# A change to a kernel

A Trainium2 kernel in Tile. Each change is traced through the code before it is run; then its result is given, and at the end why.

## The inputs

From the reference program:

~~~python
D_MODEL = 2048
BATCH = 1
SEQ = 512
DEPTH = 1
DEC_BATCH = 8
DEC_SEQ = 8
PAST_LEN = 512
PAGE_SIZE = 128
RET_HEADS = 4
RET_DK = 256
RET_DV = 256
RET_WIDTH = RET_HEADS * RET_DV
RET_CHUNK = 128
NSA_HEADS = 16
NSA_KV = 4
NSA_REP = NSA_HEADS // NSA_KV
HEAD_DIM = 64
NSA_WIDTH = NSA_HEADS * HEAD_DIM
CMP_LEN = 32
CMP_STRIDE = 16
CMP_HIDDEN = 256
SEL_BLK = 64
SEL_TOPK = 16
WINDOW = 512
WIN_QBLK = 128
SEL_QBLK = 32
SCALE = HEAD_DIM ** -0.5
D_MIX = RET_WIDTH + NSA_WIDTH
SPLITS = (RET_HEADS * RET_DK, RET_HEADS * RET_DK, RET_WIDTH, RET_WIDTH, NSA_WIDTH, 6 * NSA_KV * HEAD_DIM, 3 * NSA_HEADS)
D_IN = sum(SPLITS)
D_FF = 5632
CONV_W = 3
EPS = 1e-6
kernel_name = 'retnet_nsa_hymba_convffn_step'
_drawn_inputs = setup_inputs
def setup_inputs(seed: int = 0) -> dict:
    key = jax.random.key(seed)
    ks = iter(jax.random.split(key, 32))
    def nrm(shape, scale):
        return jax.random.normal(next(ks), shape, jnp.float32) * scale
    n_pages = PAST_LEN // PAGE_SIZE
    n_used = DEC_BATCH * n_pages
    n_pool = n_used + max(1, n_used // 4)
    win_buf = min(WINDOW, PAST_LEN)
    L = DEPTH
    return {
        'x_prompt': nrm((BATCH, SEQ, D_MODEL), 1.0),
        'x_sample': nrm((DEC_BATCH, DEC_SEQ, D_MODEL), 1.0),
        'cache_kv': nrm((L, n_pool, PAGE_SIZE, 4, NSA_KV, HEAD_DIM), 1.0),
        'cache_win': nrm((L, DEC_BATCH, win_buf, 2, NSA_KV, HEAD_DIM), 1.0),
        'state_ret': nrm((L, DEC_BATCH, RET_HEADS, RET_DK, RET_DV), 0.5),
        'state_conv': nrm((L, DEC_BATCH, CONV_W - 1, 2 * D_FF), 1.0),
        'page_table': jax.random.permutation(next(ks), n_pool)[:n_used].reshape(DEC_BATCH, n_pages).astype(jnp.int32),
        'g_attn': 1.0 + nrm((L, D_MODEL), 0.1),
        'w_in': nrm((L, D_MODEL, D_IN), D_MODEL ** -0.5),
        'q_norm': 1.0 + nrm((L, HEAD_DIM), 0.1),
        'k_norm_cmp': 1.0 + nrm((L, HEAD_DIM), 0.1),
        'k_norm_slc': 1.0 + nrm((L, HEAD_DIM), 0.1),
        'k_norm_win': 1.0 + nrm((L, HEAD_DIM), 0.1),
        'cmp_pe': nrm((L, 2, CMP_LEN, HEAD_DIM), 0.5),
        'cmp_w1': nrm((L, 2, CMP_LEN, HEAD_DIM, CMP_HIDDEN), (CMP_LEN * HEAD_DIM) ** -0.5),
        'cmp_b1': nrm((L, 2, CMP_HIDDEN), 0.01),
        'cmp_w2': nrm((L, 2, CMP_HIDDEN, HEAD_DIM), CMP_HIDDEN ** -0.5),
        'cmp_b2': nrm((L, 2, HEAD_DIM), 0.01),
        'ret_gn': 1.0 + nrm((L, RET_HEADS, RET_DV), 0.1),
        'w_out': nrm((L, D_MIX, D_MODEL), D_MIX ** -0.5),
        'g_ffn': 1.0 + nrm((L, D_MODEL), 0.1),
        'w_up': nrm((L, D_MODEL, 2 * D_FF), D_MODEL ** -0.5),
        'conv_w': nrm((L, CONV_W, 2 * D_FF), CONV_W ** -0.5),
        'conv_b': nrm((L, 2 * D_FF), 0.01),
        'w_down': nrm((L, D_FF, D_MODEL), D_FF ** -0.5),
    }
def setup_inputs(seed=0):
    import zlib
    import numpy as np
    out = dict(_drawn_inputs(seed))
    spreads = {}
    factors = {'q_norm': 3.494, 'k_norm_cmp': 8.0, 'cmp_b1': 8.0, 'cmp_b2': 8.0, 'conv_b': 8.0}
    for name, (base, spread) in spreads.items():
        noise = np.random.default_rng([zlib.crc32(name.encode()), seed]).standard_normal(out[name].shape)
        drawn = base * np.exp(spread * noise) if base else spread * noise
        out[name] = __import__('jax').numpy.asarray(drawn.astype(out[name].dtype))
    for name, factor in factors.items():
        out[name] = (out[name] * factor).astype(out[name].dtype)
    return out
~~~

## The kernel

This version passes the check below. Parts that the changes do not touch are left out, as marked.

~~~python
from collections import deque
from contextlib import ExitStack
import numpy as np
import concourse.bass as bass
from concourse import mybir
from concourse.bass import ds
F32 = mybir.dt.float32
F32R = mybir.dt.float32r
I32 = mybir.dt.int32
AF = mybir.ActivationFunctionType
ALU = mybir.AluOpType
AX = mybir.AxisListType
PSUM = bass.MemoryType.PSUM
DRAM = bass.MemoryType.DRAM
NT = 576
NP = 512
HB = 288
# ... lines 18 to 22 left out
PSB = {"fa": 4, "zp": 2}
# ... lines 24 to 26 left out
class Stream:
# ... lines 28 to 41 left out
    def add(self, key, ap, shape, sub):
        if key not in self.raws:
            self.raws[key] = (ap, shape)
            self.raw_order.append(key)
        self.chunks.append((key, sub))
        self.last_use[key] = len(self.chunks) - 1
        return len(self.chunks) - 1
# ... lines 49 to 51 left out
        t = self.k.wpool.tile([128] + list(shape), F32, name="raw", tag="raw", bufs=self.raw_bufs)
# ... lines 53 to 67 left out
        src = sub(self.raw_tiles[key])
# ... lines 69 to 90 left out
    def get(self, j):
        if j >= self.prepped:
            self.prep_to(j + 1)
        if j >= self.split:
            self._lo()
        return self.parts.pop(j)
# ... lines 97 to 101 left out
class Clock:
    def __init__(self):
        self.at = {"pe": 0.0, "dve": 0.0, "act": 0.0, "pool": 0.0, "sync": 0.0}
# ... lines 105 to 107 left out
    def issue(self, eng, outs, ins, cost, dma=0.0):
# ... lines 109 to 111 left out
        for x in ins:
            t = max(t, self.written.get(x, -1e9) + 180)
        for x in outs:
            t = max(t, self.read.get(x, -1e9) + 180)
        self.at[eng] = t + cost
# ... lines 117 to 119 left out
        for x in ins:
            self.read[x] = max(self.read.get(x, 0.0), end)
# ... lines 122 to 136 left out
    def ready(self, *tiles):
        return max([self.written.get(t.tensor.name, 0.0) for t in tiles], default=0.0)
# ... lines 139 to 186 left out
class ActCost:
    def __init__(self):
        self.table = None
    def __call__(self, f, a, kw):
        fn = a[2] if len(a) > 2 else kw.get("func")
        c = 1.0 * _n(a[0]) + (110 if kw.get("accum_out") is not None else 10)
# ... lines 193 to 205 left out
class Pool:
    def __init__(self, pool, clock, bufs):
        self.pool, self.clock, self.bufs, self.rings = pool, clock, bufs, {}
    def tile(self, shape, dtype, name, tag=None, bufs=None):
        kw = {} if bufs is None else {"bufs": bufs}
        t = self.pool.tile(shape, dtype, name=name, **({} if tag is None else {"tag": tag}), **kw)
        ring = self.rings.setdefault(tag or name, deque())
        ring.append(t.tensor.name)
        if len(ring) > (bufs or self.bufs):
            old, c = ring.popleft(), self.clock
            c.read[t.tensor.name] = max(c.read.get(old, 0.0), c.written.get(old, 0.0))
        return t
class Thread:
    def __init__(self, gen, time, last):
        self.gen, self.time, self.last, self.eng, self.done = gen, time, last, "pe", False
class Kern:
    def __init__(self, tc, a):
# ... lines 223 to 227 left out
        self.slots = {}
        self.held = set()
    def pool(self, es, name, bufs=1, **kw):
# ... lines 231 to 239 left out
        while not all(t.done for t in ths):
            yield WAIT
    def step(self, th):
        k = self.clock
        while True:
# ... lines 245 to 269 left out
            elif isinstance(d, tuple):
# ... lines 271 to 315 left out
    def split_ps(self, hi, lo, src, p):
        self.held.add(p.tensor.name)
        return self.spawn(self._split(hi, lo, src, p), first=True)
    def split_sb(self, hi, lo, src):
        return self.spawn(self._split(hi, lo, src), first=True)
    def _split(self, hi, lo, src, p=None):
# ... lines 322 to 338 left out
    def ps(self, tag):
        if tag == "zp":
            t = self.psum.tile([128, 1024], F32, name=tag, tag=tag, bufs=PSB[tag])
            self.slots.setdefault(tag, deque(maxlen=PSB[tag])).append(t.tensor.name)
            return t
        i = min(range(PSB[tag]), key=lambda i: self.bank_free(tag, i))
        t = self.psum.tile([128, 512], F32, name=tag, tag=f"{tag}{i}", bufs=1)
        self.slots[tag, i] = t.tensor.name
        return t
    def bank_free(self, tag, i):
        s = self.slots.get((tag, i))
        if s is None:
            return i - 10.0
        if s in self.held:
            return 1e18
        return max(self.clock.read.get(s, 0.0), self.clock.written.get(s, 0.0))
    def slot_free(self, tag):
        if tag == "fa":
            return min(self.bank_free(tag, i) for i in range(PSB[tag]))
        s = self.slots.get(tag, ())
        if len(s) < PSB[tag]:
            return 0.0
        return max(self.clock.read.get(s[0], 0.0), self.clock.written.get(s[0], 0.0))
    def want(self, tag, hold=False):
# ... lines 363 to 366 left out
        if hold:
            self.held.add(t.tensor.name)
        return t
    def done(self, t):
        self.held.discard(t.tensor.name)
    def zp(self):
        free = self.slot_free("zp")
        t = self.ps("zp")
        self.clock.read[t.tensor.name] = free
        return t
    @staticmethod
    def halves(ps):
        return ps.rearrange("p (a b) -> p a b", a=2)[:, :, :HB]
# ... lines 380 to 384 left out
    def gemm(self, tiles, on_kt=None, before=None, ahead=None):
        outs = [self.zp() for _ in tiles]
        nq = len(tiles[0][0])
        for q in range(nq):
            parts = [self.st.get(t[0][q]) for t in tiles]
            for i in range(4):
                if before:
                    before(tiles[0][2][4 * q + i])
                for t, o, (hi, lo) in zip(tiles, outs, parts):
# ... lines 394 to 402 left out
                    for n, (w, x, m) in enumerate(passes):
                        for h in range(2):
                            self.mm(o[:m, 512 * h:512 * h + HB], w[:, i, :m], x[:, HB * h:HB * h + HB],
# ... lines 406 to 460 left out
        p = self.ps("fa")
# ... lines 462 to 464 left out
        p = self.ps("fa")
# ... lines 466 to 492 left out
    def x_tile(self, kt):
# ... lines 494 to 496 left out
        p = self.ps("fa")
        for t in range(4):
            self.tr(p[:, 128 * t:128 * t + 128], x[:, t, 128 * i:128 * i + 128])
        if i == 0:
            if self.px:
                self.done(self.px)
            self.px = self.ps("fa")
            self.held.add(self.px.tensor.name)
# ... lines 505 to 522 left out
        src, o = (x[:, t], self.ss[:, t, b:b + 1]) if t < 4 else (d, self.ssd[:, b:b + 1])
# ... lines 524 to 536 left out
    def x_rstd(self, r):
        p = self.ps("fa")
        for t in range(4):
            self.tr(p[:, 128 * t:128 * t + 128], r[:, t:t + 1].to_broadcast([128, 128]))
        self.act(self.rstd[:, :NP], p)
        pd = self.ps("fa")
        self.tr(pd[:, :64], r[:64, 4:5].to_broadcast([64, 128]))
        self.act(self.rstd[:, NP:], pd[:, :64])
# ... lines 545 to 549 left out
    def ev(self, ps, M=128, scale=None):
        z = self.z()
        r = self.h2(self.rstd[:M])
# ... lines 553 to 558 left out
    def gates_done(self, ps):
# ... lines 560 to 564 left out
        tt(z[:48], z[:48], self.rstd[:48], ALU.mult)
# ... lines 566 to 633 left out
    def kv_done(self, kind, gp, ps):
# ... lines 635 to 643 left out
        elif kind in ("k_cmp", "v_cmp"):
# ... lines 645 to 892 left out
    def att_group(self, pool, st, g, dc, blk):
# ... lines 894 to 896 left out
        def load(kind, n):
# ... lines 898 to 901 left out
            elif kind == "q":
# ... lines 903 to 914 left out
        for i, (kind, n) in enumerate(items):
# ... lines 916 to 926 left out
            elif kind == "q":
# ... lines 928 to 1053 left out
    def att_values(self, pool, st, g, r, half, spans, P, m, ths):
# ... lines 1055 to 1118 left out
        if all(st.get((("mix", g, i), "n")) == 4 for i in range(2)):
# ... lines 1120 to 1232 left out
        add = lambda c0, c1, col: self.nc.vector.tensor_tensor_reduce(
            out=P[:, pc + c0:pc + c1], in0=p[:, c0:c1], in1=bias[:, pc + c0:pc + c1], scale=1.0,
            scalar=-3e38, op0=ALU.add, op1=ALU.max, accum_out=m[:, col:col + 1])
# ... lines 1236 to 1442 left out
        of = pool.tile([128, 2, NP], F32, name="of", tag="of")
# ... lines 1444 to 1621 left out
    def xload(self, ot, pool, tags):
        if ot < 16:
            x = pool.tile([128, NT], F32, name="xr", tag=tags[ot % 2])
            self.nc.sync.dma_start(out=x, in_=self.xT[ot])
            return x
    def part_done(self, ot, ps, x):
        h = self.z("hx")
        self.nc.vector.tensor_tensor(self.h2(h), self.halves(ps), self.h2(x), ALU.add)
        self.nc.gpsimd.dma_start(out=self.xT[ot], in_=h)
    def out_done(self, ot, ps, x):
        nc = self.nc
        i = ot % 8
        h = x
        nc.vector.tensor_tensor(self.h2(h), self.halves(ps), self.h2(x), ALU.add)
        nc.gpsimd.dma_start(out=self.xT[ot], in_=h)
        X = self.z("X")
        nc.vector.scalar_tensor_tensor(X, h, self.vec[:, 16 + ot:17 + ot], self.rstd, op0=ALU.mult, op1=ALU.mult)
# ... lines 1639 to 1644 left out
        first, second = X[:, :HB], X[:, HB:]
        parts = {}
        if ot < 8:
            t = self.z("T12")
            self.sub(t[:, :HB], second, first)
            parts = {"B11": first, "T1": t[:, :HB]}
            self.halfway = X, t
        else:
            X0, t = self.halfway
            u = self.z("T34")
            self.sub(t[:, HB:], second, t[:, :HB])
            self.sub(u[:, HB:], first, t[:, HB:])
            self.sub(u[:, :HB], second, X0[:, HB:])
            parts = {"B21": first, "T4": u[:, HB:], "T2": t[:, HB:], "B22": second, "T3": u[:, :HB]}
            if ot == 15:
                parts = {n: parts[n] for n in ("T4", "B21", "T2", "T3", "B22")}
                square()
        for n, src in parts.items():
            self.act(self.B[n][0][i // 4][:, i % 4], src)
        def rest():
# ... lines 1665 to 1667 left out
            if ot < 15:
                square()
        self.rest = rest
    def second_norm(self):
        def use(i, r):
            c, r = (slice(NP, NT), r[:, 64:128]) if i else (slice(0, NP), r)
            self.nc.vector.tensor_copy(self.rstd[:, c], r)
        yield from self.norms([self.ssq], NT, self.ones, 2048, use, self.xroot)
    def ffn_consts(self):
        nc, a = self.nc, self.a
        pool = self.fpool
        self.cw = pool.tile([128, 4, 88], F32, name="cw", tag="cw")
        for j in range(4):
# ... lines 1681 to 1686 left out
            nc.vector.tensor_copy(self.cw[:, j], p[:, :88])
            yield 0
        self.prev = pool.tile([128, 88, 16], F32, name="prev", tag="prev")
        src = self.rows_by_tile.rearrange("f r p -> (f r) p")
        for i in range(11):
# ... lines 1692 to 1696 left out
            nc.vector.tensor_copy(self.prev[:, 8 * i:8 * i + 8].rearrange("p a b -> p (a b)"), p[:, :128])
            yield 0
    PRODUCTS = {"P1": ("A11", "B11", 0), "P6": ("S2", "T2", 1), "P5": ("S1", "T1", 2), "P7": ("S3", "T3", 1),
                "P2": ("A12", "B21", 0), "P3": ("S4", "B22", 2), "P4": ("A22", "T4", 1)}
    ORDER = ("P1", "P6", "P5", "P7", "P2", "P3", "P4")
    ORDER0 = ("P1", "P4", "P2", "P5", "P6", "P3", "P7")
    PLACES = {"A22": (0, 8), "A12": (2,), "A21": (4, 10), "S2": (6,)}
# ... lines 1704 to 1706 left out
        src = self.w_up[1024 * k:1024 * k + 1024, c:c + 128].rearrange("(k p) c -> p k c", p=128)
        if name == "A11":
            t = self.wpool.tile([128, 8, 128], F32, name="raw", tag="raw", bufs=2)
# ... lines 1710 to 1718 left out
    def wsum(self, f, name):
        w = self.W
        out, x, y, op = {"S1": ("A21", "A21", "A22", ALU.add), "S2": (None, "S1", "A11", ALU.subtract),
                         "S3": ("A11", "A22", "S2", ALU.subtract), "S4": ("S2", "A12", "S2", ALU.subtract)}[name]
# ... lines 1723 to 1729 left out
        for src in self.W[f, self.PRODUCTS[self.sequence(f)[i]][0]]:
# ... lines 1731 to 1734 left out
        for n, (hi, src) in enumerate(self.parts):
# ... lines 1736 to 1749 left out
    def bank(self, b):
        return self.Z[b][:, :HB]
    def u_part(self, s, half, src):
        tt = self.nc.vector.tensor_tensor
        U, r = self.U[s], self.rstd
        if half == 0:
            tt(U[:, 2:2 + HB], src, r[:, :HB], ALU.mult)
        else:
            n = NP - HB
            tt(U[:, 2 + HB:2 + NP], src[:, :n], r[:, HB:NP], ALU.mult)
# ... lines 1760 to 1762 left out
    def u_prev(self, f, s):
        d = self.U[s][:, NP + 2:FW].rearrange("p (b i) -> p b i", i=10)
        self.nc.gpsimd.tensor_copy(d[:, :, 0:2], self.prev[:, 44 * s + f].rearrange("p (b r) -> p b r", b=8))
    def copies(self, f, i):
        p = self.sequence(f)[i]
        if p == "P1":
            z = self.z("su")
            self.s1, self.u2 = z[:, :HB], z[:, HB:]
            self.s = self.s1
            self.act(self.s1, self.bank(0))
        elif p == "P4" and f == 0:
            z = self.z("s4")
            self.s, self.p4 = z[:, :HB], z[:, HB:]
            self.act(self.p4, self.bank(1))
        elif p == "P5" and f == 0:
            self.c5 = self.z("c5")[:, :HB]
            self.act(self.c5, self.bank(2))
    def evict(self, f, i):
# ... lines 1781 to 1784 left out
        elif p == "P6":
            tt(self.u2, self.bank(1), self.s, ALU.add)
        elif p == "P7":
            u3 = self.z("u3")[:, :HB]
# ... lines 1789 to 1796 left out
        elif p == "P2":
            self.u_part(0, 0, self.bank(0))
            self.u_prev(f, 0)
        elif p == "P3":
            tt(self.u2, self.bank(2), self.u2, ALU.add)
            self.u_part(0, 1, self.u2)
        elif p == "P4":
            tt(self.s1, self.bank(1), self.s1, ALU.add)
            self.u_part(1, 0, self.s1)
    def tap(self, f, s):
        U, c, w = self.U[s], 44 * s + f, self.cw
        self.act(self.C[s], U[:, 2:FW], AF.Identity, scale=w[:, 2, c:c + 1], bias=w[:, 3, c:c + 1])
    def taps(self, f, s):
        t, U, c, w = self.C[s], self.U[s], 44 * s + f, self.cw
        for j in range(2):
            self.nc.vector.scalar_tensor_tensor(t, U[:, j:j + FW - 2], w[:, j, c:c + 1], t, op0=ALU.mult, op1=ALU.add)
    def gate(self, f):
        nc = self.nc
        A, B = self.C
        g = self.z("g")
        nc.vector.tensor_tensor(g[:, :NP], A[:, :NP], B[:, :NP], ALU.mult)
        d = lambda t: bass.AP(tensor=t.tensor, offset=t[:, NP + 2:NP + 3].offset, ap=[t.ap[0], [10, 8], [1, 8]])
        nc.vector.tensor_tensor(g[:, NP:NT].rearrange("p (b t) -> p b t", b=8), d(A), d(B), ALU.mult)
        nc.gpsimd.dma_start(out=self.gd[:, f], in_=g)
    def keep_tail(self, f, s):
        U = self.U[s]
        if f % 7 == 0:
            self.cst[s] = self.fpool.tile([128, 18, 7], F32, name="cst", tag=f"cst{s}", bufs=1)
        tail = bass.AP(tensor=U.tensor, offset=U[:, NP:NP + 1].offset, ap=[U.ap[0], [10, 9], [1, 2]])
        self.nc.gpsimd.tensor_copy(self.cst[s][:, :, f % 7].rearrange("p (k r) -> p k r", r=2), tail)
    def convolve(self, f, i):
        if f < 0:
            return
        if i == 0:
            self.tap(f, 0)
        elif i == 1:
            self.tap(f, 1)
            self.taps(f, 0)
            for s in range(2):
                self.keep_tail(f, s)
            if f % 7 == 6 or f == 43:
                for s in range(2):
                    self.spawn(self.tails(f, s))
        elif i == 2:
            self.act(self.C[0], self.C[0], AF.Silu)
        elif i == 3:
            self.taps(f, 1)
        elif i == 4:
            self.gate(f)
    LATE = {0: ((0, "S1"),), 1: ((0, "S2"),), 2: ((0, "S3"),), 3: ((0, "S4"),), 5: ((1, "S1"),), 6: ((1, "S2"),)}
    SUMS = {0: ((0, "S3"),), 2: ((0, "S4"),), 5: ((1, "S1"),), 6: ((1, "S2"),)}
    LOADS = {1: ("A11",), 2: ("A21", "A22"), 4: ("A12",)}
    def before_slot(self, f, i):
        parts = self.parts
        after = (f, i - 1) if i else (f - 1, 6)
# ... lines 1852 to 1854 left out
        elif i == 6:
            self.st.prep_to(2)
        if after[0] >= 0:
            self.copies(*after)
            if i == 4 or i == 0:
                self.evict(*after)
        if n[0] < 44:
            self.second_parts()
        if after[0] >= 0 and i not in (0, 4):
            self.evict(*after)
        self.convolve(f - 1, i)
        for df, name in (self.SUMS if f else self.LATE).get(i, ()):
            if f + df < 44:
                self.wsum(f + df, name)
        if f < 43:
            for name in self.LOADS.get(i, ()):
                self.weights(f + 1, name)
        elif i in (1, 4):
            self.st.load()
        return parts
    def tails(self, f, s):
        nc, a = self.nc, self.a
        n = f % 7 + 1
        yield self.cst[s]
        p = yield from self.want("fa", hold=True)
        self.tr(p[:126, :128], self.cst[s].rearrange("p k j -> p (k j)"))
        t = self.z("ct")[:126, :128]
        yield "act", p
        self.act(t, p[:126, :128])
        self.done(p)
        d = self.dram(f"ct{f}{s}", (126, 128))
        nc.gpsimd.dma_start(out=d, in_=t)
        cols = slice((44 * s + f - n + 1) * 128, (44 * s + f + 1) * 128)
        d = d.rearrange("(k j) p -> k j p", j=7)[:, :n]
        for rows, dst in ((slice(0, 2), a["conv_prompt"][0, 0]),
                          (slice(2, 18), a["conv_sample"][0].rearrange("b r c -> (b r) c"))):
            nc.gpsimd.dma_start(out=dst[:, cols].rearrange("k (j p) -> k j p", p=128), in_=d[rows])
    def operand(self, name, n, half):
        return self.bpool.tile([128, 4, HB], F32R, name=name + n, tag=f"{name}{n}{half}")
    def load_first(self, h):
        hi, lo = [self.operand(("B11", "T2")[h], n, 0) for n in "hl"]
        x = lo.bitcast(F32)
        self.nc.sync.dma_start(out=x, in_=self.gd[:, 0:4, HB * h:HB * h + HB])
        self.gs.append((hi, lo))
        return [lambda: self.split(hi, lo, x)]
    def build(self, c):
        names = [name for _, name, _ in (self.PRODUCTS[p] for p in self.ORDER)]
        B = self.B = {name: [self.operand(name, n, c % 2) for n in "hl"] for name in names}
        x = {name: B[name][1].bitcast(F32) for name in names}
        k = 8 * c - 4
        for name, kt, h in (("B11", k, 0), ("T1", k, 1), ("B22", k + 4, 1), ("B21", k + 4, 0)):
            self.nc.sync.dma_start(out=x[name], in_=self.gd[:, kt:kt + 4, HB * h:HB * h + HB])
        first = lambda n, c, src: self.act(B[n][0][:, c], src)
        second = lambda n, c, src: self.sub(B[n][1][:, c], src, B[n][0].bitcast(F32)[:, c])
        todo, t = [], {}
        def temp(n, c, p, q):
            t[n] = self.z("t")[:, :2 * HB].rearrange("p (k c) -> p k c", k=2)
            self.sub(t[n], p, q)
            first(n, c, t[n])
        def steps(c):
            b11, b12, b21, b22 = [x[n][:, c] for n in ("B11", "T1", "B21", "B22")]
            yield lambda: temp("T3", c, b22, b12)
            yield lambda: (temp("T1", c, b12, b11), second("T3", c, t["T3"]))
            yield lambda: (temp("T2", c, b22, t["T1"]), second("T1", c, t["T1"]))
            yield lambda: (second("T2", c, t["T2"]), self.sub(t["T2"], b21, t["T2"]), first("T4", c, t["T2"]))
            yield lambda: second("T4", c, t["T2"])
        for c in (slice(0, 2), slice(2, 4)):
            todo += steps(c)
        al = slice(0, 4)
        todo[8:8] = [lambda: (first("B11", al, x["B11"]), first("B21", al, x["B21"]))]
        todo += [lambda: (second("B11", al, x["B11"]), first("B22", al, x["B22"])),
                 lambda: second("B21", al, x["B21"]), lambda: second("B22", al, x["B22"])]
        return todo, B
    def down_weights(self, n, part):
        if n >= 40:
            return
        r, c = 512 + 1024 * (n // 8), 256 * (n % 8) + 128 * part
        src = self.w_down[r:r + 1024, c:c + 128].rearrange("(k p) c -> p k c", p=128)
        if part == 0:
            t = self.wpool.tile([128, 8, 128], F32, name="raw", tag="raw", bufs=2)
            self.nc.sync.dma_start(out=t, in_=src)
            self.V[n, "A11"], self.V[n, "A12"] = t[:, :4], t[:, 4:]
        else:
# ... lines 1938 to 1943 stand in the diff
        if n >= 40:
            return
        v = self.V
        out, x, y, op = {"S1": ("A21", "A21", "A22", ALU.add), "S2": (None, "S1", "A11", ALU.subtract),
                         "S3": ("A11", "A22", "S2", ALU.subtract), "S4": ("S2", "A12", "S2", ALU.subtract)}[name]
        v[n, name] = v[n, out] if out else self.vblock(name.lower())
        self.nc.vector.tensor_tensor(v[n, name], v[n, x], v[n, y], op)
    def down_first(self, t):
        if t < 280:
            src = self.V[t // 7, self.PRODUCTS[self.ORDER[t % 7]][0]]
            hi = self.wpool.tile([128, 4, 128], F32R, name="whi", tag="whi", bufs=4)
            self.act(hi, src)
            self.vs[t] = hi, src
    def down_second(self, t):
        if t < 280:
            hi, src = self.vs[t]
            lo = self.wpool.tile([128, 4, 128], F32R, name="wlo", tag="wlo", bufs=4)
            self.sub(lo, src, hi.bitcast(F32))
            self.vs[t] = hi, lo
    def down_product(self, t, B):
        _, name, bank = self.PRODUCTS[self.ORDER[t % 7]]
        first = t % 7 < 3
        o = self.bank(bank)
        hi, lo = self.vs.pop(t)
        bhi, blo = B[name]
        for n, (w, x) in enumerate(((hi, bhi), (hi, blo), (lo, bhi))):
            for kt in range(4):
                self.mm(o, w[:, kt], x[:, kt], first and n == 0 and kt == 0, n == 2 and kt == 3, skip_group_check=True)
                if kt % 2:
                    self.pump()
    def down_evict(self, t):
        n, p = t // 7, self.ORDER[t % 7]
        c, j = n // 8, n % 8
        add = lambda out, x: self.nc.vector.tensor_tensor(out, x, out, ALU.add)
        Y = self.Y[j] if j < 7 else None
        bank = self.bank(self.PRODUCTS[p][2])
        a, b = [[self.hT[2 * j + m][:, HB * h:HB * h + HB] for h in range(2)] for m in range(2)]
        if p == "P1":
            if Y is None:
                for x in (a[1], b[1], b[0]):
                    add(x, bank)
            elif c == 0:
                self.act(Y, bank)
            else:
                add(Y, bank)
            return
        add({"P6": a[1], "P3": a[1], "P5": b[1], "P7": b[1], "P2": a[0], "P4": b[0]}[p], bank)
        if c == 4:
            if p in ("P6", "P5", "P2") and j < 7:
                add({"P6": a[1], "P5": b[1], "P2": b[0]}[p], Y)
            elif p in ("P3", "P4"):
                self.spawn(self.store_y(2 * j + (p == "P4")))
    def load_h(self, ot):
        t = self.hT[ot] = self.place(ot, name="hT")
        self.nc.sync.dma_start(out=t, in_=self.xT[ot])
    def store_y(self, ot):
        nc, a = self.nc, self.a
        h = self.hT[ot]
        p = yield from self.want("fa")
        for t in range(4):
            self.tr(p[:, 128 * t:128 * t + 128], h[:, 128 * t:128 * t + 128])
        yt = self.z("yt")[:, :512].rearrange("p (a b) -> p a b", a=4)
        self.act(yt, p.rearrange("p (a b) -> p a b", a=4))
        yield 0
        p = yield from self.want("fa")
        self.tr(p[:64, :128], h[:, NP:NT])
        yd = self.z("yd")[:64, :128]
        nc.vector.tensor_copy(yd, p[:64, :128])
        c = slice(128 * ot, 128 * ot + 128)
        nc.sync.dma_start(out=a["y_prompt"][0, :, c].rearrange("(t p) c -> p t c", p=128), in_=yt)
        nc.sync.dma_start(out=a["y_sample"].rearrange("b t d -> (b t) d")[:, c], in_=yd)
        yield 0
    def run(self):
        tc, nc, a = self.tc, self.nc, self.a
        with ExitStack() as es:
            pool = lambda n: self.pool(es, n)
            self.dpool = es.enter_context(tc.tile_pool(name="scr", bufs=1, space=DRAM))
            self.psum = es.enter_context(tc.tile_pool(name="ps", bufs=1, space=PSUM))
            self.cpool = pool("consts")
            self.wpool = pool("w")
# ... lines 2024 to 2056 left out
            self.rstd = self.cpool.tile([128, NT], F32, name="rstd")
            with ExitStack() as xs:
# ... lines 2059 to 2067 left out
                def before(kt):
# ... lines 2069 to 2076 left out
                    elif kt % 4 == 2:
# ... lines 2078 to 2105 left out
            for n, (p, ids) in enumerate(jobs):
# ... lines 2107 to 2114 left out
                elif p[0] == "gates":
                    self.add_post(self.gates_done(ps))
                elif p[0] == "q":
                    self.add_post(self.q_done(p[1], ps))
                else:
                    self.add_post(self.ret_done(p[1], *p[2], ps))
            x = [self.xload(ot, pp, ("cos", "sin")) for ot in range(2)]
            for ot in range(16):
                ps, = self.gemm([(outs[0][ot], 128, list(range(8, 16)), self.mixs)], before=self.mixed)
                self.part_done(ot, ps, x.pop(0))
                x.append(self.xload(ot + 2, pp, ("cos", "sin")))
            self.drain()
            mid.close()
            lower.close()
            self.finish(es, late, w_down)
    def background(self):
        yield from self.compress()
        yield from self.attend()
        yield from self.decode()
        yield from self.retention()
    def finish(self, es, outs, w_down):
        nc, a = self.nc, self.a
        self.fpool = self.pool(es, "ffn", side="right")
        self.bpool = self.pool(es, "big", side="right")
        self.spawn(self.ffn_consts())
        self.cst, self.ssq, self.W = [None, None], None, {}
        self.B = {name: [[self.operand(name, n, half) for half in range(2)] for n in "hl"]
                  for _, name, _ in self.PRODUCTS.values()}
        order = [o for i in range(8) for o in (i, i + 8)]
        def xload(n):
            if n < 16:
                x = self.z("xr")
                nc.sync.dma_start(out=x, in_=self.xT[order[n]])
                return x
        def free(kt):
            if kt == 0:
                self.weights(0, "A11")
                self.weights(0, "A22")
            elif kt in (1, 2):
                self.weights(0, ("A12", "A21")[kt - 1])
            elif kt == 6:
                self.U = [self.place(12 + s, (128, FW), "u") for s in range(2)]
                for U in self.U:
                    nc.gpsimd.memset(U[:, 0:2], 0.0)
            elif kt == 7:
                self.C = [self.place(14 + s, (128, FW - 2), "C") for s in range(2)]
                self.first_parts(0, 0)
                self.second_parts()
        def later(kt):
            if kt == 4 and self.rest:
                self.rest()
                self.rest = None
        x, self.rest = xload(0), None
        for n, ot in enumerate(order):
            last = n == 15
            ps, = self.gemm([(outs[ot], 128, list(range(8)), self.mixs)],
                            on_kt=lambda kt: (later(kt), last and free(kt)), before=self.mixed)
            nx = xload(n + 1)
            self.out_done(ot, ps, x)
            x = nx
        self.rest()
        norm = self.spawn(self.second_norm(), first=True)
        self.Z = [self.zp(), self.zp(), self.ps("fa")]
        self.held.add(self.Z[2].tensor.name)
        self.gs, self.hT = [], {}
        self.gd = self.dram("gd", (128, 44, NT))
        self.st = Stream(self, 2, 4)
        downs = self.add_down(w_down, 0)
        self.w_down = w_down
        win = a["win_sample"].rearrange("l b t k g d -> (l b) t (k g d)")
        todo = []
        for f in range(44):
            for i in range(7):
                if f == 0 and i == 3:
                    self.until(lambda: norm.done and not self.threads)
                parts = self.before_slot(f, i)
                if i > 3 and todo:
                    todo.pop(0)()
                self.product(f, i, parts)
                if f == 43 and i in (0, 1):
                    todo += self.load_first(i)
            if 2 <= f < 18:
                b, t = (f - 2) // 2, 252 * (f % 2)
                nc.gpsimd.dma_start(out=win[b, t:t + 252],
                                    in_=a["cache_win"][0, b, 8 + t:260 + t].rearrange("t k g d -> t (k g d)"))
# ... lines 2200 to 2207 stand in the diff
    def down(self, downs):
# ... lines 2209 to 2217 stand in the diff
            o = self.zp()
            for kt in range(4):
                for n, (w, x) in enumerate(((hi, 0), (lo, 0), (hi, 1))):
                    for h in range(2):
                        self.mm(o[:, 512 * h:512 * h + HB], w[:, kt], self.gs[h][x][:, kt],
                                kt == 0 and n == 0, kt == 3 and n == 2)
# ... lines 2224 to 2265 stand in the diff
        ids = []
        for o2 in range(8):
            ap = w[512 * c:512 * c + 512, 256 * o2:256 * o2 + 256].rearrange("(k p) c -> p k c", p=128)
            for s in range(2):
                ids.append(self.st.add(("down", c, o2), ap, (4, 256), lambda t, s=s: t[:, :, 128 * s:128 * s + 128]))
        return ids
def constants():
    f = np.float32
    c = {"c_ident": np.eye(128, dtype=f)}
    ls = np.arange(128, dtype=f) * (f(1) / f(127))
    ls[-1] = 1
    inv = f(1) / np.power(10000.0, ls.astype(np.float64)).astype(f)
    pos = np.concatenate([np.arange(NP), np.tile(NP + np.arange(8), 8)]).astype(f)
    ang = (pos[None] * inv[:, None]).astype(f).astype(np.float64)
    c["c_cos"], c["c_sin"] = np.cos(ang).astype(f), np.sin(ang).astype(f)
    q = np.arange(128)[:, None]
    d = q - (np.arange(512)[None] - 384)
    c["c_dist"] = np.where(d >= 0, d, 1e33).astype(f)
    n = np.arange(32)
    d = (128 * np.arange(4)[None, :, None] + q[:, :, None]) - (16 * n + 31)[None, None, :]
    c["c_distc"] = np.where((d >= 0) & (n < 31)[None, None, :], d, 1e33).astype(f)
    c["c_blk"] = (np.arange(128)[:, None] // 32 == np.arange(4)[None]).astype(f)
    slope = np.repeat(np.exp2(-8.0 * np.arange(1, 17) / 16).astype(f), 8)[:, None]
    t = np.tile(np.arange(8), 16)[:, None]
    pages, new = 512 + t - np.arange(512)[None], t - np.arange(8)[None]
    cm = 512 + t - (16 * n + 31)[None]
    b = lambda dist, ok: np.where(ok, -slope * dist.astype(f), f(-1e30)).astype(f)
    c["c_bdec"] = np.concatenate([b(pages, pages >= 0), b(new, new >= 0), b(cm, (cm >= 0) & (n < 31)[None]),
                                  b(new, new >= 0), b(pages, pages < 512)], 1)
    g = np.array(GAM)
    d = np.arange(512)[None] - np.arange(128)[:, None]
    c["c_dret"] = np.stack([np.where(d >= 0, x ** np.maximum(d, 0).astype(np.float64), 0.0) for x in g]).astype(f)
    r = np.arange(128)
    zeta = np.stack([np.stack([x ** (511.0 - (128 * j + r)) for j in range(4)] + [x ** (7.0 - r % 8)], 1)
                     for x in g], 1)
    bm = ((r % 64)[:, None] // 8 == np.arange(8)[None])
    i = np.arange(64)
    xi = np.broadcast_to(np.stack([x ** (i % 8 + 1.0) for x in g])[None], (128, 4, 64))
    same = (i[:, None] // 8 == i[None] // 8) & (i[None] >= i[:, None])
    dm = np.stack([np.where(same, x ** np.maximum(i[None] - i[:, None], 0).astype(np.float64), 0.0) for x in g], 1)
    dm = np.concatenate([dm, dm])
    c["c_ret"] = np.concatenate([zeta.reshape(128, 20), bm.reshape(128, 8), xi.reshape(128, 256),
                                 dm.reshape(128, 256)], 1).astype(f)
    return {k: np.ascontiguousarray(v) for k, v in c.items()}
_INS = ['x_prompt', 'x_sample', 'cache_kv', 'cache_win', 'state_ret', 'state_conv', 'page_table', 'g_attn', 'w_in',
        'q_norm', 'k_norm_cmp', 'k_norm_slc', 'k_norm_win', 'cmp_pe', 'cmp_w1', 'cmp_b1', 'cmp_w2', 'cmp_b2',
        'ret_gn', 'w_out', 'g_ffn', 'w_up', 'conv_w', 'conv_b', 'w_down']
_OUTS = [('y_prompt', (1, 512, 2048)), ('y_sample', (8, 8, 2048)), ('kv_prompt', (1, 1, 512, 4, 4, 64)),
         ('kv_sample', (1, 8, 8, 4, 4, 64)), ('win_prompt', (1, 1, 512, 2, 4, 64)),
         ('win_sample', (1, 8, 512, 2, 4, 64)), ('ret_prompt', (1, 1, 4, 256, 256)),
         ('ret_sample', (1, 8, 4, 256, 256)), ('conv_prompt', (1, 1, 2, 11264)), ('conv_sample', (1, 8, 2, 11264))]
def kernel(**inputs):
    import concourse.bacc as _bacc
    import concourse.tile as _tile
    from concourse.bass_utils import run_bass_kernel_spmd as _run
    nc = _bacc.Bacc("TRN2", target_bir_lowering=False, num_devices=1, dynamic_dma_scratch_size=8192)
    arrays, aps = {}, {}
    for name, x in [(n, np.ascontiguousarray(inputs[n])) for n in _INS] + list(constants().items()):
        arrays[name] = x
        aps[name] = nc.dram_tensor(name, x.shape, mybir.dt.from_np(x.dtype), kind="ExternalInput").ap()
    for name, shape in _OUTS:
        aps[name] = nc.dram_tensor(name, shape, F32, kind="ExternalOutput").ap()
    with _tile.TileContext(nc) as tc:
        Kern(tc, aps).run()
    r = _run(nc, [arrays], core_ids=[0])
    return tuple(r.results[0][name] for name, _ in _OUTS)
~~~

## The check

Each version is built for the chip and then run in the instruction-level simulator with its race detector on. The run must end, and the outputs must be finite and agree with the reference within bounds. A version can fail by a data race, a semaphore race, a deadlock, NaN or inf, wrong values, a read of memory that it has not written, or a refusal by the build. The simulator fills memory that was never written with NaN and refuses most reads of bytes that still belong to an earlier tile. Tile gives a tile its slot at its first write; tiles of one tag take their slots in the order in which the code first writes them, while other ready work may be reordered; a deadlock over slots is found when the kernel is built. The race detector takes semaphore waits and drains, with what follows from them, as order. Queue order serves between TensorE's matmuls and transposes, except in the row-tile case below; on another engine it does not order a compute instruction's write after an earlier compute instruction's read, whatever the distance. It also counts as data races, when nothing orders them, two engines on one PSUM bank and 32-partition quadrant, reads included; two matmuls from different row tiles of one tiling mode into one bank and quadrant; and two Pool instructions in which different Q7 cores both read or both write the same 16 partitions, the cores being counted from each operand's start partition. A wait on an engine's compute instruction covers its earlier compute instructions. Most reads of SBUF or PSUM bytes last written under another tensor's name are refused, padding included.

## Change 1, to the kernel above

~~~diff
--- before.py
+++ after.py
@@ -1938,6 +1938,8 @@
             for k in range(2):
                 t = self.V[n, f"A2{k + 1}"] = self.vblock(f"a2{k + 1}")
                 self.nc.sync.dma_start(out=t, in_=src[:, 4 * k:4 * k + 4])
+            t = self.V[n, "S1"] = self.V[n, "A21"]
+            self.nc.gpsimd.dma_start(out=t, in_=src[:, 4:], accum_op=ALU.add)
     def vblock(self, name):
         return self.z(name)[:, :512].rearrange("p (k c) -> p k c", k=4)
     def down_sum(self, n, name):
@@ -2200,8 +2202,6 @@
         while todo:
             todo.pop(0)()
         self.evict(43, 6)
-        for i in range(5):
-            self.convolve(43, i)
         self.done(self.Z[2])
         self.down(downs)
         self.drain()
@@ -2209,9 +2209,6 @@
         for ot in range(2):
             self.load_h(ot)
         self.V, self.vs = {}, {}
-        Y4 = self.fpool.tile([128, 4, HB], F32, name="Y4", tag="prev")
-        Y1 = self.fpool.tile([128, HB], F32, name="Y1", tag="cw")
-        self.Y = [Y4[:, i] for i in range(4)] + [self.rstd[:, :HB], self.rstd[:, HB:], Y1]
         todo, B = self.build(1)
         for ot in range(16):
             hi, lo = self.st.get(downs[ot])
@@ -2224,42 +2221,51 @@
                     if n < 2:
                         self.pump()
             self.st.prep_to(downs[ot] + 5)
+            for i in ((0, 1), (2, 3, 4))[ot] if ot < 2 else ():
+                self.convolve(43, i)
             h = self.h2(self.hT[ot])
             self.nc.vector.tensor_tensor(h, self.halves(o), h, ALU.add)
             if ot + 2 < 16:
                 self.load_h(ot + 2)
             if 0 < ot < 15:
                 todo.pop(0)()
-            if ot == 11:
-                self.down_weights(0, 1)
-            elif ot == 13:
-                self.down_weights(0, 0)
-            elif ot == 14:
-                self.down_sum(0, "S1")
-                self.down_first(0)
-                self.down_sum(0, "S2")
-                self.down_second(0)
-                self.down_first(1)
-        self.down_second(1)
-        self.Z = [self.zp(), self.zp(), self.ps("fa")]
-        self.held.add(self.Z[2].tensor.name)
+            if ot in (11, 12):
+                self.down_weights(ot - 11, 1)
+            elif ot in (13, 14):
+                self.down_weights(ot - 13, 0)
+        Y4 = self.fpool.tile([128, 4, HB], F32, name="Y4", tag="prev")
+        Y1 = self.fpool.tile([128, HB], F32, name="Y1", tag="cw")
+        self.Y = [Y4[:, i] for i in range(4)] + [self.rstd[:, :HB], self.rstd[:, HB:], Y1]
+        self.down_sum(0, "S2")
+        for t in range(2):
+            self.down_first(t)
+        self.down_second(0)
+        A, C = self.zp(), self.ps("fa")
+        bs = self.zp(), self.ps("fa")
+        for t in (C, bs[1]):
+            self.held.add(t.tensor.name)
         for t in range(280):
             n, i = t // 7, t % 7
             if t % 56 == 0 and t:
                 B = nextB
-            if t % 56 == 0 and t < 224:
-                todo, nextB = self.build(2 + t // 56)
+            if i == 6:
+                self.down_sum(n + 1, "S2")
             self.down_first(t + 2)
             if t:
                 self.down_evict(t - 1)
-            self.down_second(t + 2)
-            for m, name in {0: ((n, "S3"),), 2: ((n, "S4"),), 4: ((n + 1, "S1"),), 5: ((n + 1, "S2"),)}.get(i, ()):
+            if i == 0:
+                self.Z = [A, bs[n % 2], C]
+            self.down_second(t + 1)
+            for m, name in {0: ((n, "S3"),), 2: ((n, "S4"),)}.get(i, ()):
                 self.down_sum(m, name)
+            if t % 56 == 0 and t < 224:
+                todo, nextB = self.build(2 + t // 56)
             if n % 8 and i in (3, 6) and todo:
                 todo.pop(0)()
-            if i == 1:
-                self.down_weights(n + 1, 1)
-                self.down_weights(n + 1, 0)
+            if i == 5:
+                self.down_weights(n + 2, 0)
+            elif i == 6:
+                self.down_weights(n + 2, 1)
             self.down_product(t, B)
         self.down_evict(279)
     def add_down(self, w, c):
~~~

### Trace

1. The hunks in order.
 - `down_weights`, part 1: `V[n,"S1"]` becomes an alias of the `A21` block. A gpsimd DMA with `accum_op=ALU.add` adds `src[:, 4:]` onto it.
 - `finish`: the five `convolve(43, i)` calls leave the place before `self.down`.
 - `down` head: the allocation of `Y4`, `Y1` and `self.Y` (tags `prev`, `cw`) leaves the place before `build(1)`.
 - `down` ot loop: `convolve(43, 0..1)` runs at ot 0 and `convolve(43, 2..4)` at ot 1. Weights of n=0 and n=1 load at ot 11 to 14 (tags `raw` and the z ring). `Y4`/`Y1` are made after the loop.
 - PSUM: `self.Z` of three tiles becomes `A`, `C` and `bs`, two `zp` and two `fa` tiles, with `C` and `bs[1]` held.
 - t loop: S2 moves to i=6, `down_second` goes to t+1, S1 sums go, `Z` is switched at i=0, `build` moves later, and weights n+2 load at i=5 and i=6.

2. Is the accumulating DMA legal and correct? `t` is `z[:, :512]` viewed as [128, 4, 128] in fp32, and `src[:, 4:]` is [128, 4, 128] in fp32. The Trainium skill's DMA page ties accumulate to SWDGE, and gpsimd issues it. That page also warns that another access to the same bytes must be separated by the earlier DMA's semaphore. The earlier sync DMA writes the same tile `t`, so Tile tracks the overlap and makes the wait. The old `S1` was `("A21", "A21", "A22", ALU.add)`, in place in A21: the same value. Nothing reads the plain A21 otherwise. Closed.

3. Does `convolve(43, ...)` still meet its inputs? `tap` and `taps` read `self.U`, `self.C` and `self.cw`. `Y1` with tag `cw` and `Y4` with tag `prev` are now made after the ot loop. `evict(43, 6)` has filled `U[1]` before. `place(12..15)` is first reused by `load_h(12)` at ot=10, long after `gate(43)` at ot=1. `gate` writes `gd[:, 43]`. `build(1)` reads k = 4 to 11 of `gd`, and only `build(5)`, k = 36 to 43, needs tile 43; it is called at t=168. Closed.

4. Are the weight states right at each split? Take n=1, so t = 7 to 13.
 - A11: `down_first(7)` at t=5, `down_second(7)` at t=6. S3 overwrites A11 at t=7, after both.
 - S2: made at t=6 by `down_sum(n + 1, "S2")` just before `down_first(8)`. Its second half is at t=7, S3 reads it at t=7, and S4 overwrites it at t=9.
 - S1: first at t=7, second at t=8. S3: first at t=8, second at t=9.
 - A12: first at t=9, second at t=10. S4: first at t=10, second at t=11. A22: first at t=11, second at t=12.
 For n=0, S2 is made before the loop, then firsts 0 and 1 and second 0. At t=0 come first 2 and second 1, then the product. At the end, `down_first` and `down_second` stop at 280 and `down_sum` at n=40. The order is right.

5. Does the `raw` ring of two hold? Weights n+2 part 0 are written at i=5 of n. The last reads of n's raw tile are S3's second at i=2 and A12's second at i=3, so they precede it. Before the loop, raw of n=1 is asked for at ot 14. The stream's reads of its last raw do not depend on the new load, so no cycle shows. The z ring carries up to five weight blocks plus temporaries at i=6. Its depth is in omitted lines, so nothing is concluded from it.

6. Does the switch of bank 1 follow the evictions? At i=0, `down_evict(t - 1)` runs before `self.Z = [A, bs[n % 2], C]`, so P4 of n-1 is read from the old bank. P6 then starts the other one with `first` true. `down_evict(279)` uses n=39's Z. This logic is sound if the four tiles are in different slots.

7. Are they? The code is:
 `A, C = self.zp(), self.ps("fa")`
 `bs = self.zp(), self.ps("fa")`
 `for t in (C, bs[1]): self.held.add(t.tensor.name)`
 `ps("fa")` takes `min(range(4), key=bank_free)` and makes the tile with `tag=f"{tag}{i}", bufs=1`. It sets `self.slots[tag, i]` but neither `clock.read` nor `clock.written`. Only `zp()` sets a read time. `self.psum` is entered straight from `tc.tile_pool`, not through the `Pool` wrapper, so no time is inherited.

8. Trace by hand. Suppose the banks' last accesses are at model times 900, 910, 920 and 930 (any positive numbers). `C` takes fa0, and `slots["fa", 0]` becomes C's name. The second `zp()` does not touch fa slots. The second `ps("fa")` evaluates `bank_free("fa", 0)`: C is not None and is not in `held`, because `held.add` comes two lines later. It returns `max(read.get(s, 0.0), written.get(s, 0.0))` = 0.0. The other banks give positive times, or 1e18 if a `tails` thread holds one. The `i - 10.0` branch needs a bank never used, and all four have served thousands of evictions. The minimum is bank 0 again. `bs[1]` therefore has C's tag, which has a single slot.

9. Could the removed form have had the same fault? It made one `fa` tile and held it at once; `x_tile` likewise holds `px` before another `ps("fa")`. Two unwritten, unheld `fa` tiles in a row are new here.

10. What follows from sharing? The first write of C is P5 of n=0, t=2. The first write of `bs[1]` is P6 of n=1, t=8, since `bs[1 % 2]` is Z[1]. That write needs C's slot, released only after all accesses to C, which continue to n=39 (P5 and P3 use bank 2). Is any of these behind `bs[1]`? For n=1, `down_evict` of P6 adds Z[1] into `a[1]`, and P3's eviction adds C into the same `a[1]`. The P3 eviction is a read-modify-write of `a[1]`, so it waits for the P6 eviction. That waits for the P6 matmuls into `bs[1]`, and they wait for C's release, which waits for the P3 eviction. This is a cycle through true data dependencies, so no reordering removes it.

11. Could it turn into a race or wrong values instead? Tile gives the slot at the first write and only after release, so the two tiles never overlap in time. The scheduler finds nothing ready instead, and such a deadlock over slots is found when the kernel is built.

12. Weighing: the accumulating DMA, moved convolution, weight rotation and eviction order close. The z depth stays unseen. The fa bank chosen twice is certain on every schedule, because the allocation choice is made by Python code before scheduling. The forecast is that the build stops with a deadlock over the slot of one `fa` tag, met at the P6 product of n=1.

Verdict before the run: it deadlocks (chance of passing: 4 in 100).

### Result

The version deadlocked.

~~~text
DeadlockException: Deadlock detected!
Tile raw_31265 (needed by I-31266, InstDMACopy from kernel.py::158) is waiting for a slot of tag 'raw' (without tag= or offset=, a tile's tag is its name) of pool 'w' (bufs=2); all of that tag's slots are held by raw_30981, raw_31132.
Tile fa_31022 (needed by I-31193, InstMatmult from kernel.py::158) is waiting for a slot of tag 'fa2' of pool 'ps' (bufs=1); all of that tag's slots are held by fa_31020.
If the tiles on a line above must be live at the same time, raise bufs= for their tag or give some of them another tag.
  line 2334, in kernel: with _tile.TileContext(nc) as tc:
~~~

## Trying a fix

Steps 7, 8 and 10 found this fault: fa_31020 is `C`, fa_31022 is `bs[1]`, both tagged 'fa2' with bufs=1, and I-31193 is likely the first P6 matmul of n=1. The wait of raw_31265 likely follows from it. `C` must be held before the second choice.

~~~diff
--- before.py
+++ after.py
@@ -2242,7 +2242,7 @@
         self.down_second(0)
         A, C = self.zp(), self.ps("fa")
+        self.held.add(C.tensor.name)
         bs = self.zp(), self.ps("fa")
-        for t in (C, bs[1]):
-            self.held.add(t.tensor.name)
+        self.held.add(bs[1].tensor.name)
         for t in range(280):
             n, i = t // 7, t % 7
~~~

With `C` held, `bank_free` gives its bank 1e18, so `bs[1]` takes another tag and the cycle at P6 goes. Two `fa` banks remain for `store_y`, and nothing more of PSUM is asked for. The two raw tiles rotate once n=1 can finish. What stays open is the unseen depth of the z ring in the steady loop, and the accumulating DMA, which no completed run has tested. Neither was named in the message, so a pass is likely. Chance of passing: 79 in 100.

The patched version passed the check.

The pass confirms that holding `C` before the second choice removes the deadlock, and the wait for a `raw` slot went with it, as the try thought likely. The patch cures the fault and adds no order beyond what two separate banks need; it gives up no part of the change. No printed line calls for the same mending. The run does not test the accumulating DMA alone, and the patched version was not run on a chip.

## Why change 1 failed

The rule comes from the kernel's own code: `bank_free` returns 1e18 only `if s in self.held`, and a tile that is neither held nor touched reads as 0.0, although its bank already has an owner. Before the change, `down` made a single `fa` tile for its products and held it at once, so no second choice could meet it unheld.

On a chip. The build stops while the instructions are being ordered, so no program exists and nothing reaches a chip.

The trace in hindsight. The forecast was right. Step 8 decided it, by showing that `C` reads as 0.0 before it is held; step 10 gave the cycle, and its t=2, t=8 and n=39 recount correctly.

Step 7 overreaches with "Only `zp()` sets a read time": `Pool.tile` and `Clock.issue` set `read` too. Among the printed lines that create PSUM tiles it does hold.

Step 8's "served thousands of evictions" is a guess, since most users of `fa` are left out. Its bank 0 was an assumed example; the message names another bank. Step 9's claim that the pattern is new rests on printed lines.

The patched version keeps the accumulating DMA, the moved convolution, the weight rotation and the z ring, and it passed, so the depth of the z ring, which step 5 left open, is settled for the check.

To carry over. When a change makes two PSUM tiles in a row through a picker that chooses the bank by recorded reads, writes and holds, check that the first tile is held or written before the second is chosen, since an untouched, unheld tile can look like the freest bank.
